# A change to a kernel

A Trainium2 kernel in Tile. Each change is traced through the code before it is run; then its result is given, and at the end why.

## The inputs

From the reference program:

~~~python
D_MODEL = 1024
BATCH = 1
SEQ = 1024
DEPTH = 1
POOL_WINDOWS = (2, 4, 8, 16)
N_POOL_GROUPS = len(POOL_WINDOWS)
POOL_GROUP_DIM = D_MODEL // 8
POOL_W = N_POOL_GROUPS * POOL_GROUP_DIM
FOX_HEADS = 8
FOX_HEAD_DIM = 64
FOX_W = FOX_HEADS * FOX_HEAD_DIM
Q_BLOCK = 128
OFF_POOL = 0
OFF_Q = OFF_POOL + POOL_W
OFF_K = OFF_Q + FOX_W
OFF_V = OFF_K + FOX_W
OFF_F = OFF_V + FOX_W
OFF_GP = OFF_F + FOX_HEADS
OFF_GF = OFF_GP + D_MODEL
IN_W = OFF_GF + D_MODEL
N_MEM = 256
X_HEADS = 4
X_HEAD_DIM = 128
X_W = X_HEADS * X_HEAD_DIM
D_FF = 2816
CONV_WIDTH = 3
RMS_EPS = 1e-6
kernel_name = "hybrid_pool_fox_memxattn_convffn"
_drawn_inputs = setup_inputs
def setup_inputs(seed: int = 0) -> dict:
    key = jax.random.key(seed)
    ks = jax.random.split(key, 32)
    L, D = DEPTH, D_MODEL
    f32 = jnp.float32
    def nrm(k, shape, fan_in):
        return jax.random.normal(k, shape, f32) * (fan_in ** -0.5)
    def gain(k):
        return 1.0 + 0.05 * jax.random.normal(k, (L, D), f32)
    b_forget = (jnp.linspace(1.0, 5.0, FOX_HEADS, dtype=f32)[None, :]
                + 0.1 * jax.random.normal(ks[5], (L, FOX_HEADS), f32))
    return {
        "x": jax.random.normal(ks[0], (BATCH, SEQ, D), f32),
        "mem": jax.random.normal(ks[1], (BATCH, N_MEM, D), f32),
        "mix_pre_g": gain(ks[2]),
        "mix_post_g": gain(ks[3]),
        "w_in": nrm(ks[4], (L, D, IN_W), D),
        "b_forget": b_forget,
        "pool_w": nrm(ks[6], (L, N_POOL_GROUPS, POOL_GROUP_DIM, POOL_GROUP_DIM), POOL_GROUP_DIM),
        "pool_scale": 1.0 + 0.1 * jax.random.normal(ks[7], (L, POOL_W), f32),
        "w_pool_br": nrm(ks[8], (L, POOL_W, D), POOL_W),
        "w_fox_br": nrm(ks[9], (L, FOX_W, D), FOX_W),
        "w_mix_out": nrm(ks[10], (L, D, D), D),
        "xa_pre_g": gain(ks[11]),
        "xa_post_g": gain(ks[12]),
        "mem_g": gain(ks[13]),
        "w_xq": nrm(ks[14], (L, D, X_W), D),
        "w_xkv": nrm(ks[15], (L, D, 2 * X_W), D),
        "w_xo": nrm(ks[16], (L, X_W, D), X_W),
        "ffn_pre_g": gain(ks[17]),
        "ffn_post_g": gain(ks[18]),
        "w_up": nrm(ks[19], (L, D, 2 * D_FF), D),
        "conv_w": nrm(ks[20], (L, CONV_WIDTH, 2 * D_FF), CONV_WIDTH),
        "conv_b": 0.01 * jax.random.normal(ks[21], (L, 2 * D_FF), f32),
        "w_down": nrm(ks[22], (L, D_FF, D), D_FF),
    }
def setup_inputs(seed=0):
    import zlib
    import numpy as np
    out = dict(_drawn_inputs(seed))
    spreads = {}
    factors = {'conv_b': 7.643}
    for name, (base, spread) in spreads.items():
        noise = np.random.default_rng([zlib.crc32(name.encode()), seed]).standard_normal(out[name].shape)
        drawn = base * np.exp(spread * noise) if base else spread * noise
        out[name] = __import__('jax').numpy.asarray(drawn.astype(out[name].dtype))
    for name, factor in factors.items():
        out[name] = (out[name] * factor).astype(out[name].dtype)
    return out
~~~

## The kernel

This version passes the check below.

~~~python
import math
from contextlib import ExitStack
import concourse.bass as bass
import concourse.tile as tile
from concourse import mybir
from concourse.masks import make_identity
from concourse._compat import with_exitstack
F32 = mybir.dt.float32
F32R = mybir.dt.float32r
BF16 = mybir.dt.bfloat16
AF = mybir.ActivationFunctionType
ALU = mybir.AluOpType
AX = mybir.AxisListType
P = 128
S = 1024
D = 1024
M = 256
NH = 8
DH = 64
XH = 4
FF = 2816
NJ = FF // P
KT = D // P
NT = S // P
EPS = 1e-6
NEG = -1e30
WINDOWS = (2, 4, 8, 16)
VF = 4 * DH + NH
@with_exitstack
def hybrid_kernel(ctx, tc, out, x, mem, gains, b_forget, w_fm, w_v0, w_v1, pool_w, pool_scale,
                  w_pool_br, w_fox_br, w_mix_out, w_xq, w_xk, w_xv, w_xo, w_up, conv_w, conv_b,
                  w_down):
    nc = tc.nc
    const = ctx.enter_context(tc.tile_pool(name="const", bufs=1))
    sm = ctx.enter_context(tc.tile_pool(name="sm", bufs=16))
    hp = ctx.enter_context(tc.tile_pool(name="hp", bufs=4))
    wp = ctx.enter_context(tc.tile_pool(name="wp", bufs=2))
    ap = ctx.enter_context(tc.tile_pool(name="ap", bufs=28))
    ps = ctx.enter_context(tc.tile_pool(name="ps", bufs=4, space=bass.MemoryType.PSUM))
    dram = ctx.enter_context(tc.tile_pool(name="dram", bufs=1, space=bass.MemoryType.DRAM))
    mix_post_g, mix_pre_g, xa_pre_g, xa_post_g, mem_g, ffn_pre_g, ffn_post_g = (
        gains[k] for k in ("mix_post", "mix_pre", "xa_pre", "xa_post", "mem", "ffn_pre", "ffn_post"))
    uid = [0]
    def nm(s):
        uid[0] += 1
        return f"{s}_{uid[0]}"
    def slot(shape=(P, 1024), dt=F32, s="a"):
        return ap.tile(list(shape), dt, tag="A", name=nm(s))
    def hslot(s="h"):
        return hp.tile([P, KT, 512], F32R, tag="H", name=nm(s))
    def small(cols=1, s="s"):
        return sm.tile([P, cols], F32, tag=f"s{cols}", name=nm(s))
    wide = [ps.tile([P, 1024], F32, tag=f"w{i}", name=f"wide{i}", bufs=1) for i in range(2)]
    banks = [ps.tile([P, 512], F32, tag=f"b{i}", name=f"bank{i}", bufs=1) for i in range(4)]
    rings = {}
    def ring(**kinds):
        rings.clear()
        for k, ids in kinds.items():
            rings[k] = [list(ids), 0]
    def bank(kind="q"):
        r = rings[kind]
        r[1] += 1
        return banks[r[0][(r[1] - 1) % len(r[0])]]
    wcount = [0]
    def wbank():
        wcount[0] += 1
        return wide[(wcount[0] - 1) % 2]
    def halves(w):
        return [w[:, :512], w[:, 512:]]
    ring(q=(0, 1, 2, 3))
    def f32(a):
        return a.bitcast(F32)
    def split(hi, lo, src):
        nc.scalar.activation(hi, src, AF.Copy)
        nc.vector.tensor_tensor(lo, src, f32(hi), ALU.subtract)
    def column_halves(k2, n):
        return w_mix_out[k2][:, :, n * 512:(n + 1) * 512]
    stream = [w_fm[4 + h] for h in range(NH)] + [w_fm[i] for i in (3, 2, 1, 0)]
    for first, br in ((12, w_pool_br), (20, w_fox_br)):
        for m in range(8):
            stream += [w_fm[first + m], br[m]]
    for half in range(2):
        stream += [column_halves(k2, n) for n in range(2) for k2 in range(4)]
    stream += [w_xk[i] for i in range(XH)] + [w_xv[i] for i in range(4)] + [w_xq[i] for i in range(XH)]
    for j in range(NJ):
        stream += [w_up[j], w_up[NJ + j]]
    stream += [w_down[j * P:(j + 1) * P, :] for n in (NJ, NJ - 4) for j in range(n)]
    issued, taken = [], [0]
    def issue():
        src = stream[len(issued)]
        cols = 1
        for d in src.shape[1:]:
            cols *= d
        raw = wp.tile([P, 1024], F32, tag="wr", name=nm("wr"))
        hi = wp.tile([P, 1024], F32R, tag="wh", name=nm("wh"))
        lo = wp.tile([P, 1024], F32R, tag="wl", name=nm("wl"))
        dst = raw[:, :cols]
        if len(src.shape) == 3:
            dst = dst.rearrange("p (k n) -> p k n", k=src.shape[1])
        nc.sync.dma_start(out=dst, in_=src)
        split(hi[:, :cols], lo[:, :cols], raw[:, :cols])
        issued.append((hi, lo))
    def wload():
        while len(issued) < min(taken[0] + 2, len(stream)):
            issue()
        taken[0] += 1
        return issued[taken[0] - 1]
    def mm3(o, lh, ll, rh, rl, start, stop):
        nc.tensor.matmul(o, lh, rh, start=start, stop=False)
        nc.tensor.matmul(o, lh, rl, start=False, stop=False)
        nc.tensor.matmul(o, ll, rh, start=False, stop=stop)
    ident = const.tile([P, P], F32, name="ident")
    make_identity(nc, ident)
    identb = const.tile([P, P], BF16, name="identb")
    nc.vector.tensor_copy(identb, ident)
    maskb = const.tile([P, P], BF16, name="maskb")
    nc.gpsimd.memset(maskb, 0.0)
    nc.gpsimd.affine_select(out=maskb, in_=maskb, compare_op=ALU.is_ge, fill=NEG, base=0,
                            pattern=[[-1, P]], channel_multiplier=1)
    mhalf = const.tile([P, 1], F32, name="mhalf")
    nc.gpsimd.memset(mhalf, -0.5)
    rcnt = const.tile([P, 16], F32, name="rcnt")
    for t in range(16):
        nc.gpsimd.memset(rcnt[:, t:t + 1], 1.0 / (t + 1))
    zf = const.tile([P, NT, NH], F32, name="zf")
    def gain_tile(g, eng=None):
        t = slot(s="g")
        (eng or nc.sync).dma_start(out=t, in_=g.partition_broadcast(P))
        return t
    def rstd_of(ss):
        ms = small()
        nc.gpsimd.tensor_scalar(ms, ss, 1.0 / D, EPS, ALU.mult, ALU.add)
        r = small()
        nc.gpsimd.tensor_tensor(r, ms, mhalf, ALU.pow)
        return r
    def norm_to(h, src, g):
        ss = small()
        nc.scalar.activation(h, src, AF.Square, accum_out=ss)
        r = rstd_of(ss)
        nc.vector.scalar_tensor_tensor(h, src, r, g, ALU.mult, ALU.mult)
    def transpose_pair(pair, dst, cols):
        for k2 in range(KT // 2):
            b = bank("q").rearrange("p (k t) -> p k t", k=2)
            for kk in range(2):
                for t in range(2):
                    nc.tensor.transpose(b[:, kk, t * P:(t + 1) * P],
                                        pair[t][:, (2 * k2 + kk) * P:(2 * k2 + kk + 1) * P], ident)
            hi, lo = dst(k2)
            split(hi, lo, b)
    def feature_major(w, hT, o, halves=(0, 1), nk=KT, off=0):
        wh, wl = w
        for k in range(nk):
            ks = slice((off + k) * P, (off + k + 1) * P)
            st, sp = k == 0, k == nk - 1
            for h in halves:
                nc.tensor.matmul(o[h], wh[:, ks], hT[h][0][:, k], start=st, stop=False)
            for h in halves:
                nc.tensor.matmul(o[h], wh[:, ks], hT[h][1][:, k], start=False, stop=False)
            for h in halves:
                nc.tensor.matmul(o[h], wl[:, ks], hT[h][0][:, k], start=False, stop=sp)
    h1 = [(hslot(), hslot()) for _ in range(2)]
    xr = [slot(s="x") for _ in range(3)]
    nc.sync.dma_start(out=xr[0], in_=x[:P, :])
    g = gain_tile(mix_pre_g, nc.scalar)
    nc.sync.dma_start(out=xr[1], in_=x[P:2 * P, :])
    hr = [slot(s="hn") for _ in range(4)]
    wv = [(slot(dt=F32R, s="wvh"), slot(dt=F32R, s="wvl")) for _ in range(4)]
    vt = [[slot((P, 2, 4, P), F32R, s="v") for _ in range(4)] for _ in range(2)]
    def load_wv(src, n):
        raws = [slot(s="wvr") for c in range(4)]
        for c in range(4):
            nc.sync.dma_start(out=raws[c][:, :2 * n], in_=src[c])
        for c in range(4):
            raw = raws[c]
            split(wv[c][0][:, :2 * n], wv[c][1][:, :2 * n], raw[:, :2 * n])
    def v_tile(t, half, n):
        hh, tt = h1[t // 4], slice((t % 4) * P, (t % 4 + 1) * P)
        o = wbank()
        for k in range(KT):
            wh, wl = (w[:, (k % 2) * n:(k % 2 + 1) * n] for w in wv[k // 2])
            mm3(o[:, :n], hh[0][:, k, tt], hh[1][:, k, tt], wh, wl, k == 0, k == KT - 1)
        ov = o[:, :256].rearrange("p (h d) -> p h d", d=DH)
        v = vt[half][t // 2][:, t % 2]
        split(v[:, :, :DH], v[:, :, DH:], ov)
        if half == 0:
            nc.vector.tensor_add(zf[:, t], o[:, 256:256 + NH], bf_bc)
    bf_bc = const.tile([P, NH], F32, name="bf_bc")
    nc.gpsimd.dma_start(out=bf_bc, in_=b_forget.partition_broadcast(P))
    psc = const.tile([P, 4], F32, name="psc")
    nc.gpsimd.dma_start(out=psc, in_=pool_scale)
    cwt = const.tile([P, 3, 2 * NJ], F32, name="cwt")
    nc.gpsimd.dma_start(out=cwt, in_=conv_w)
    cbt = const.tile([P, 2 * NJ], F32, name="cbt")
    nc.gpsimd.dma_start(out=cbt, in_=conv_b)
    for t in range(NT):
        xt, h = xr[t % 3], hr[t % 4]
        if t > 1:
            nc.sync.dma_start(out=xt, in_=x[t * P:(t + 1) * P, :])
        norm_to(h, xt, g)
        if t == 1:
            load_wv(w_v0, VF)
        if t % 2:
            half, c0 = t // 4, (t % 4 - 1) * P
            transpose_pair((hr[(t - 1) % 4], h),
                           lambda k2: tuple(h1[half][j][:, 2 * k2:2 * k2 + 2, c0:c0 + 256] for j in range(2)),
                           None)
            v_tile(t - 1, 0, VF)
            v_tile(t, 0, VF)
    def tiny(s):
        return sm.tile([P, NT * NH], F32, tag="tiny", name=nm(s), bufs=5)
    zz = zf.rearrange("p t h -> p (t h)")
    e_, s_, q_, d_, s2_ = (tiny(t) for t in ("e", "s", "q", "d", "s2"))
    m_ = e_
    nc.vector.scalar_tensor_tensor(d_, zz, -1.0, zz, ALU.mult, ALU.max)
    nc.scalar.activation(e_, d_, AF.Exp, scale=-1.0)
    nc.vector.tensor_scalar(d_, e_, 2.0, None, ALU.add)
    nc.vector.reciprocal(d_, d_)
    nc.vector.tensor_tensor(s_, e_, d_, ALU.mult)
    nc.vector.tensor_tensor(s2_, s_, s_, ALU.mult)
    nc.vector.tensor_scalar(q_, s2_, 1.0 / 17, None, ALU.mult)
    for k in range(7, 0, -1):
        nc.vector.scalar_tensor_tensor(q_, q_, 1.0 / (2 * k + 1), s2_, ALU.add, ALU.mult)
    nc.vector.scalar_tensor_tensor(q_, q_, 1.0, s_, ALU.add, ALU.mult)
    nc.vector.tensor_scalar(m_, zz, 0.0, None, ALU.min)
    lf = d_
    nc.vector.scalar_tensor_tensor(lf, q_, -2.0, m_, ALU.mult, ALU.add)
    lfv = lf.rearrange("p (t h) -> p t h", h=NH)
    cs = slot((P, S), F32R, s="cs")
    ct = slot((NH, S), F32, s="ct")
    qk = slot((P, 2, 512), F32R, s="qk")
    qksc = const.tile([P, 1], F32, name="qksc")
    nc.gpsimd.memset(qksc[:DH], DH ** -0.5)
    nc.gpsimd.memset(qksc[DH:], 1.0)
    on8 = slot((NH, 512), F32, s="on8")
    nc.gpsimd.memset(on8, 1.0)
    for hf in range(2):
        b = bank("q")
        for t in range(4):
            nc.tensor.transpose(b[:NH, t * P:(t + 1) * P], lfv[:, hf * 4 + t], ident)
        nc.vector.tensor_tensor_scan(ct[:, hf * 512:(hf + 1) * 512], on8, b[:NH], 0.0 if hf == 0 else ct[:, 511:512],
                                     ALU.mult, ALU.add)
    nc.vector.tensor_copy(cs[0:NH], ct)
    nc.vector.tensor_tensor(cs[32:32 + NH], ct, f32(cs[0:NH]), ALU.subtract)
    nc.vector.tensor_scalar(cs[64:64 + NH], f32(cs[0:NH]), -1.0, None, ALU.mult)
    nc.vector.tensor_scalar(cs[96:96 + NH], f32(cs[32:32 + NH]), -1.0, None, ALU.mult)
    load_wv(w_v1, 256)
    for t in range(NT):
        v_tile(t, 1, 256)
    qs = [slot((P, S), F32R, s="qs") for _ in range(2)]
    qe = [slot((P, S), F32R, s="qe") for _ in range(2)]
    kd = [slot((P, S), F32R, s="kd") for _ in range(2)]
    ke = [slot((P, S), F32R, s="ke") for _ in range(2)]
    pr = [slot(s="pr") for _ in range(2)]
    ptr = [[slot((P, 4, 256), F32R, s="pt") for _ in range(2)] for _ in range(3)]
    pcount, ptcount = [0], [0]
    o_raw = [None] * 4
    for j in range(2):
        nc.gpsimd.memset(f32(qe[j][DH:DH + 4]), 1.0)
        nc.gpsimd.memset(f32(ke[j][DH:DH + 4]), 1.0)
    ring(t=(0, 1), m=(2,), j=(3,))
    LEAD = 6
    def project(h):
        j = h % 2
        wh, wl = wload()
        for hf in range(2):
            c = slice(hf * 512, (hf + 1) * 512)
            b = bank("j")
            for k in range(KT):
                ks = slice(k * P, (k + 1) * P)
                mm3(b, wh[:, ks], wl[:, ks], h1[hf][0][:, k], h1[hf][1][:, k], k == 0, k == KT - 1)
                if k < KT - 1:
                    yield
            if hf == 0:
                nc.sync.dma_start(out=f32(qe[j][DH + 2:DH + 3]), in_=f32(cs[h:h + 1]))
                nc.sync.dma_start(out=f32(qe[j][DH + 3:DH + 4]), in_=f32(cs[32 + h:33 + h]))
                nc.sync.dma_start(out=f32(ke[j][DH:DH + 1]), in_=f32(cs[64 + h:65 + h]))
                nc.sync.dma_start(out=f32(ke[j][DH + 1:DH + 2]), in_=f32(cs[96 + h:97 + h]))
            qkh, qkl = qk[:, 0, :], qk[:, 1, :]
            nc.scalar.activation(qkh, b, AF.Copy, scale=qksc)
            nc.vector.scalar_tensor_tensor(qkl, b, qksc, f32(qkh), ALU.mult, ALU.subtract)
            for dst, src in ((qs[j][:DH, c], qkh[:DH]), (kd[j][:DH, c], qkh[DH:]), (qs[j][DH:, c], qkl[:DH]),
                             (kd[j][DH:, c], qkh[DH:]), (qe[j][:DH, c], qkh[:DH]), (ke[j][:DH, c], qkl[DH:])):
                nc.sync.dma_start(out=f32(dst), in_=f32(src))
            yield
    def softmax_rows(h, i, sums):
        j = h % 2
        n = (i + 1) * P
        qt = slice(i * P, (i + 1) * P)
        b = wbank()
        for c0 in range(0, n, 512):
            w = max(min(n - c0, 512), 256)
            bo = b[:, c0:c0 + w]
            nc.tensor.matmul(bo, qs[j][:, qt], kd[j][:, c0:c0 + w], start=True, stop=False)
            last = c0 + w >= n
            nc.tensor.matmul(bo, qe[j][:DH + 4, qt], ke[j][:DH + 4, c0:c0 + w], start=False, stop=not last)
            if last:
                nc.tensor.matmul(b[:, n - P:n], identb, maskb, start=False, stop=True)
        mx = small()
        nc.vector.tensor_reduce(mx, b[:, :n], AX.X, ALU.max, negate=True)
        pt = pr[pcount[0] % len(pr)]
        pcount[0] += 1
        nc.scalar.activation(pt[:, :n], b[:, :n], AF.Exp, bias=mx, accum_out=sums)
        return pt
    rd = dram.tile([NH // 2, 2, S], F32, name="rd")
    def normalise(hp_, sums):
        r = sm.tile([P, 2 * NT], F32, tag="rs", name=nm("rs"), bufs=2)
        nc.vector.reciprocal(r, sums.rearrange("p a t -> p (a t)"))
        b = bank("m")
        nc.tensor.transpose(b[:2 * NT, :P], r, ident)
        rt = sm.tile([2 * NT, P], F32, tag="rt", name=nm("rt"), bufs=1)
        nc.vector.tensor_copy(rt, b[:2 * NT, :P])
        nc.sync.dma_start(out=rd[hp_].rearrange("a (t p) -> (a t) p", p=P), in_=rt)
        rb = slot(s="rb")
        for a in range(2):
            nc.sync.dma_start(out=rb[a * DH:(a + 1) * DH], in_=rd[hp_, a].partition_broadcast(DH))
        nc.vector.tensor_mul(o_raw[hp_], o_raw[hp_], rb)
    def step(gen, n):
        for _ in range(n):
            next(gen, None)
    step(project(0), 99)
    us = {}
    def pool_inputs(gi):
        wh, wl = wload()
        us[gi] = slot(s="u")
        for hf in range(2):
            c = slice(hf * 512, (hf + 1) * 512)
            b = bank("j")
            for k in range(KT):
                ks = slice(k * P, (k + 1) * P)
                mm3(b, wh[:, ks], wl[:, ks], h1[hf][0][:, k], h1[hf][1][:, k], k == 0, k == KT - 1)
                if k < KT - 1:
                    yield
            nc.scalar.activation(us[gi][:, c], b, AF.Copy)
            yield
    fill = [project(h) for h in range(1, NH)] + [pool_inputs(3), pool_inputs(2)]
    filler = (u for f in fill for u in f)
    step(filler, LEAD)
    for h in range(NH):
        if h % 2 == 0:
            o_raw[h // 2] = slot(s="o")
            sums = sm.tile([P, 2, NT], F32, tag="sums", name=nm("sums"), bufs=2)
        for c in range(4):
            ng = c // 2 + 1
            pts = []
            for _ in range(ng):
                pts.append(ptr[ptcount[0] % 3])
                ptcount[0] += 1
            for j in range(2):
                nc.gpsimd.memset(f32(pts[-1][j][:, (2 * c + 1) % 4, :P]), 0.0)
            for i in (2 * c, 2 * c + 1):
                pt = softmax_rows(h, i, sums[:, h % 2, i:i + 1])
                step(filler, 2)
                qh = slice((i % 2) * P, (i % 2 + 1) * P)
                for g4 in range(ng):
                    ks = [k for k in range(4 * g4, 4 * g4 + 4) if k <= i]
                    b = bank("t").rearrange("p (k t) -> p k t", t=P)
                    for a, k in enumerate(ks):
                        nc.tensor.transpose(b[:, a], pt[:, k * P:(k + 1) * P], ident)
                    a = len(ks)
                    split(pts[g4][0][:, :a, qh], pts[g4][1][:, :a, qh], b[:, :a])
            o = bank("m")
            nk = 2 * c + 2
            for k in range(nk):
                v = vt[h // 4][k // 2][:, k % 2, h % 4]
                for j in range(2):
                    nc.tensor.matmul(o[:, :256], v, pts[k // 4][j][:, k % 4], start=k + j == 0,
                                     stop=k == nk - 1 and j == 1)
            dst = o_raw[h // 2][DH * (h % 2):DH * (h % 2) + DH, c * 256:(c + 1) * 256]
            t64 = sm.tile([DH, 256], F32, tag="t64", name=nm("t64"), bufs=2)
            nc.scalar.activation(t64, o[:DH, :256], AF.Copy)
            nc.vector.tensor_add(dst, t64, o[DH:, :256])
        if h % 2 == 1:
            normalise(h // 2, sums)
    ring(q=(0, 1), j=(2, 3))
    mixed = [(slot((P, S), F32R, s="mxh"), slot((P, S), F32R, s="mxl")) for _ in range(4)]
    pwh, pwl = (slot((P, 512), F32R, s="pw") for _ in range(2))
    pwr = slot(s="pwr")
    nc.sync.dma_start(out=pwr[:, :512], in_=pool_w)
    split(pwh, pwl, pwr[:, :512])
    def pooled(gi):
        win, u = WINDOWS[gi], us[gi]
        cur, sh = u, 1
        bufs = [slot(s="ws"), slot(s="ws")]
        lv = 0
        while sh < win:
            to = bufs[lv % 2]
            nc.vector.tensor_copy(to[:, :sh], cur[:, :sh])
            nc.vector.tensor_add(to[:, sh:], cur[:, sh:], cur[:, :S - sh])
            cur, sh, lv = to, sh * 2, lv + 1
        pld = bufs[lv % 2]
        nc.vector.scalar_tensor_tensor(pld[:, win - 1:], cur[:, win - 1:], 1.0 / win, u[:, win - 1:],
                                       ALU.mult, ALU.subtract)
        nc.vector.tensor_tensor(pld[:, :win - 1], cur[:, :win - 1], rcnt[:, :win - 1], ALU.mult)
        nc.vector.tensor_tensor(pld[:, :win - 1], pld[:, :win - 1], u[:, :win - 1], ALU.subtract)
        ph, pl = slot((P, S), F32R, s="ph"), slot((P, S), F32R, s="pl")
        split(ph, pl, pld)
        return ph, pl
    def mix_group(gi, pld):
        ph, pl = pld
        gs = slice(gi * P, (gi + 1) * P)
        for hf in range(2):
            c = slice(hf * 512, (hf + 1) * 512)
            b = bank()
            mm3(b, pwh[:, gs], pwl[:, gs], ph[:, c], pl[:, c], True, True)
            nc.scalar.activation(mixed[gi][0][:, c], b, AF.Copy, scale=psc[:, gi:gi + 1])
            nc.vector.scalar_tensor_tensor(mixed[gi][1][:, c], b, psc[:, gi:gi + 1], f32(mixed[gi][0][:, c]),
                                           ALU.mult, ALU.subtract)
    t1 = [slot(s="t1") for _ in range(8)]
    def gate():
        w = wload()
        og = wbank()
        feature_major(w, h1, halves(og))
        sg = slot(s="sg")
        nc.scalar.activation(sg, og, AF.Sigmoid)
        return sg
    def branch(m, sg, src, combine):
        br = wload()
        ob = [bank("q"), bank("q")]
        for k in range(4):
            ks = slice(k * P, (k + 1) * P)
            for hf in range(2):
                c = slice(hf * 512, (hf + 1) * 512)
                mm3(ob[hf], br[0][:, ks], br[1][:, ks], src[k][0][:, c], src[k][1][:, c], k == 0, k == 3)
        for hf in range(2):
            combine(m, slice(hf * 512, (hf + 1) * 512), sg, ob[hf])
    def put(m, c, sg, b):
        nc.vector.tensor_mul(t1[m][:, c], b, sg[:, c])
    def add(m, c, sg, b):
        nc.vector.tensor_mul(sg[:, c], b, sg[:, c])
        nc.vector.tensor_add(t1[m][:, c], t1[m][:, c], sg[:, c])
    step(filler, 99)
    pl3, pl2 = pooled(3), pooled(2)
    step(pool_inputs(1), 99)
    step(pool_inputs(0), 99)
    mix_group(3, pl3)
    pl1 = pooled(1)
    mix_group(2, pl2)
    pl0 = pooled(0)
    sg = gate()
    mix_group(1, pl1)
    mix_group(0, pl0)
    ring(q=(0, 1, 2, 3))
    for m in range(8):
        if m:
            sg = gate()
        branch(m, sg, mixed, put)
    ofox = []
    for j in range(4):
        hi, lo = slot((P, S), F32R, s="oh"), slot((P, S), F32R, s="ol")
        split(hi, lo, o_raw[j])
        ofox.append((hi, lo))
    for m in range(8):
        sg = gate()
        branch(m, sg, ofox, add)
        if m == 2:
            gm = gain_tile(mem_g)
            mT = [(slot((P, 4, M), F32R, s="mth"), slot((P, 4, M), F32R, s="mtl")) for _ in range(2)]
            mn = []
            for t in range(2):
                mt = slot(s="m")
                hm = slot(s="mn")
                nc.sync.dma_start(out=mt, in_=mem[t * P:(t + 1) * P, :])
                norm_to(hm, mt, gm)
                mn.append(hm)
        if m == 4:
            transpose_pair(mn, lambda k2: tuple(mT[k2 // 2][j][:, 2 * (k2 % 2):2 * (k2 % 2) + 2, :]
                                                for j in range(2)), None)
    x1d = dram.tile([S, D], F32, name="x1d")
    x2d = dram.tile([S, D], F32, name="x2d")
    def post_norm_add(yg, ss, xt):
        r = rstd_of(ss)
        nc.vector.scalar_tensor_tensor(xt, yg, r, xt, ALU.mult, ALU.add)
    def sum2(s2):
        s1 = small()
        nc.gpsimd.tensor_add(s1, s2[:, 0:1], s2[:, 1:2])
        return s1
    g_post, g_pre = gain_tile(mix_post_g), gain_tile(xa_pre_g)
    h2 = [(hslot(), hslot()) for _ in range(2)]
    msr = [slot((P, 2, 512), F32R, s="ms") for _ in range(2)]
    for half in range(2):
        c = slice(half * 512, (half + 1) * 512)
        ys = [slot(s="y") for _ in range(4)]
        s2s = [small(2, s="ss") for _ in range(4)]
        junk = slot((P, 512), s="junk")
        for n in range(2):
            acc = [h for w in wide for h in halves(w)] if n == 0 else banks
            for k2 in range(KT // 2):
                wh, wl = wload()
                for kk in range(2):
                    k = 2 * k2 + kk
                    msp = msr[k % 2]
                    split(msp[:, 0], msp[:, 1], t1[k][:, c])
                    ns = slice(kk * 512, (kk + 1) * 512)
                    for t in range(4):
                        tt = slice(t * P, (t + 1) * P)
                        mm3(acc[t], msp[:, 0, tt], msp[:, 1, tt], wh[:, ns], wl[:, ns], k == 0, k == KT - 1)
            for t in range(4):
                nc.scalar.activation(junk, acc[t], AF.Square, accum_out=s2s[t][:, n:n + 1])
                ns = slice(n * 512, (n + 1) * 512)
                nc.vector.tensor_mul(ys[t][:, ns], acc[t], g_post[:, ns])
        for t in range(4):
            tg = half * 4 + t
            xt = slot(s="xr")
            nc.sync.dma_start(out=xt, in_=x[tg * P:(tg + 1) * P, :])
            post_norm_add(ys[t], sum2(s2s[t]), xt)
            nc.sync.dma_start(out=x1d[tg * P:(tg + 1) * P, :], in_=xt)
            norm_to(ys[t], xt, g_pre)
            if t % 2:
                transpose_pair((ys[t - 1], ys[t]),
                               lambda k2: tuple(h2[half][j][:, 2 * k2:2 * k2 + 2, (t - 1) * P:(t + 1) * P]
                                                for j in range(2)), None)
    kx = [slot((P, XH, M), F32R, s="kx") for _ in range(2)]
    for h in range(XH):
        w = wload()
        b = wbank()
        for k in range(KT):
            ks = slice(k * P, (k + 1) * P)
            mh, ml = (mT[k // 4][j][:, k % 4] for j in range(2))
            mm3(b[:, :M], w[0][:, ks], w[1][:, ks], mh, ml, k == 0, k == KT - 1)
        split(kx[0][:, h], kx[1][:, h], b[:, :M])
    vx = [slot((P, 2, 512), F32R, s="vx") for _ in range(2)]
    acc = halves(wbank())
    for c in range(4):
        w = wload()
        for t in range(2):
            for kk in range(2):
                k = 2 * c + kk
                mh, ml = (mT[k // 4][j][:, k % 4, t * P:(t + 1) * P] for j in range(2))
                ns = slice(kk * 512, (kk + 1) * 512)
                mm3(acc[t], mh, ml, w[0][:, ns], w[1][:, ns], k == 0, k == KT - 1)
    for t in range(2):
        split(vx[0][:, t], vx[1][:, t], acc[t])
    scale = 1.0 / math.sqrt(P)
    xq = [[slot((P, 2, 512), F32R, s="xq") for _ in range(XH)] for _ in range(2)]
    def xquery(h):
        wh, wl = wload()
        o = halves(wbank())
        for k in range(KT):
            ks = slice(k * P, (k + 1) * P)
            for hf in range(2):
                mm3(o[hf], wh[:, ks], wl[:, ks], h2[hf][0][:, k], h2[hf][1][:, k], k == 0, k == KT - 1)
            if k < KT - 1:
                yield
        for hf in range(2):
            nc.scalar.activation(xq[hf][h][:, 0], o[hf], AF.Copy, scale=scale)
            nc.vector.scalar_tensor_tensor(xq[hf][h][:, 1], o[hf], scale, f32(xq[hf][h][:, 0]),
                                           ALU.mult, ALU.subtract)
        yield
    step(xquery(0), 99)
    step(xquery(1), 99)
    filler = (u for h in (2, 3) for u in xquery(h))
    woh, wol = hslot("woh"), hslot("wol")
    wohv, wolv = (w.rearrange("p k n -> p (k n)").rearrange("p (k n) -> p k n", k=4) for w in (woh, wol))
    def load_wo():
        for k in range(4):
            raw = wp.tile([P, 1024], F32, tag="wr", name=nm("wr"))
            nc.sync.dma_start(out=raw, in_=w_xo[k * P:(k + 1) * P, :])
            split(wohv[:, k], wolv[:, k], raw)
    h3 = [(hslot(), hslot()) for _ in range(2)]
    pxr = [slot((P, 2, 2, M), s="px") for _ in range(2)]
    pxn = [0]
    ring(s=(0, 1), t=(2,), a=(3,), q=(0, 1))
    def xscores(pair, t):
        half, tt = t // 4, slice((t % 4) * P, (t % 4 + 1) * P)
        px = pxr[pxn[0] // 2 % 2][:, pxn[0] % 2]
        pxn[0] += 1
        mx, sums, r = small(2), small(2), small(2)
        b = bank("s").rearrange("p (h m) -> p h m", h=2)
        for a in range(2):
            h = 2 * pair + a
            mm3(b[:, a], xq[half][h][:, 0, tt], xq[half][h][:, 1, tt], kx[0][:, h], kx[1][:, h], True, True)
        nc.vector.tensor_reduce(mx, b, AX.X, ALU.max, negate=True)
        for a in range(2):
            nc.scalar.activation(px[:, a], b[:, a], AF.Exp, bias=mx[:, a:a + 1], accum_out=sums[:, a:a + 1])
        nc.vector.reciprocal(r, sums)
        for a in range(2):
            nc.vector.tensor_scalar(px[:, a], px[:, a], r[:, a:a + 1], None, ALU.mult)
        return px
    def xtranspose(t, px, pT):
        qc = slice((t % 2) * P, (t % 2 + 1) * P)
        b = bank("t").rearrange("p (h m t) -> p h m t", h=2, m=2)
        for a in range(2):
            for mt in range(2):
                nc.tensor.transpose(b[:, a, mt], px[:, a, mt * P:(mt + 1) * P], ident)
        for a in range(2):
            split(pT[a][:, 0, :, qc], pT[a][:, 1, :, qc], b[:, a])
    def xvalues(pair, pT):
        ox = slot((P, 2, 2, 256), F32R, s="ox")
        for a in range(2):
            h = 2 * pair + a
            b = bank("a")[:, :256]
            hs = slice(h * P, (h + 1) * P)
            for mt in range(2):
                mm3(b, vx[0][:, mt, hs], vx[1][:, mt, hs], pT[a][:, 0, mt], pT[a][:, 1, mt], mt == 0, mt == 1)
            split(ox[:, a, 0], ox[:, a, 1], b)
        return ox
    def new_pT():
        return [slot((P, 2, 2, 256), F32R, s="pT") for _ in range(2)]
    pT0 = []
    for t in range(NT):
        px = xscores(0, t)
        step(filler, 2)
        if t % 2 == 0:
            pT0.append(new_pT())
        xtranspose(t, px, pT0[-1])
        if t == 3:
            load_wo()
    g_post, g_pre = gain_tile(xa_post_g), gain_tile(ffn_pre_g)
    junk = slot(s="junk")
    def xout(q4, ox):
        yr = []
        for t in range(2):
            tt = slice(t * P, (t + 1) * P)
            tg = 2 * q4 + t
            xt = slot(s="xr")
            nc.sync.dma_start(out=xt, in_=x1d[tg * P:(tg + 1) * P, :])
            y = slot(s="y")
            yr.append(y)
            b = wbank()
            for k in range(XH):
                for n in range(2):
                    ns = slice(n * 512, (n + 1) * 512)
                    o = ox[k // 2][:, k % 2]
                    mm3(b[:, ns], o[:, 0, tt], o[:, 1, tt], wohv[:, k, ns], wolv[:, k, ns], k == 0, k == 3)
            ss = small()
            nc.scalar.activation(junk, b, AF.Square, accum_out=ss)
            nc.vector.tensor_mul(y, b, g_post)
            post_norm_add(y, ss, xt)
            nc.sync.dma_start(out=x2d[tg * P:(tg + 1) * P, :], in_=xt)
            norm_to(y, xt, g_pre)
        return yr
    def xtrans(q4, yr):
        c0 = (q4 % 2) * 256
        transpose_pair(yr, lambda k2: tuple(h3[q4 // 2][j][:, 2 * k2:2 * k2 + 2, c0:c0 + 256] for j in range(2)), None)
    yrs = []
    pxs = [xscores(1, t) for t in (0, 1)]
    ox0 = [xvalues(0, pT0[0])]
    pT1 = new_pT()
    for t in (0, 1):
        xtranspose(t, pxs[t], pT1)
    for q4 in range(4):
        if q4 < 3:
            pxs = [xscores(1, 2 * q4 + 2 + t) for t in (0, 1)]
            ox0.append(xvalues(0, pT0[q4 + 1]))
        ox1 = xvalues(1, pT1)
        yrs.append(xout(q4, (ox0[q4], ox1)))
        if q4 < 3:
            pT1 = new_pT()
            for t in (0, 1):
                xtranspose(t, pxs[t], pT1)
        if q4 in (1, 2):
            xtrans(q4 - 1, yrs[q4 - 1])
    act = [slot(s="act") for _ in range(NJ)]
    cg = [slot(s="cg") for _ in range(2)]
    ring(q=(0, 1), u=(2, 3, 0, 1))
    def conv(dst, o, m, hf, zt):
        w0, w1, w2 = (cwt[:, i, m:m + 1] for i in range(3))
        b, d = o[hf], dst[:, hf * 512:(hf + 1) * 512]
        nc.scalar.activation(d, b, AF.Identity, bias=cbt[:, m:m + 1], scale=w2)
        nc.vector.scalar_tensor_tensor(d[:, 1:], b[:, :511], w1, d[:, 1:], ALU.mult, ALU.add)
        nc.vector.scalar_tensor_tensor(d[:, 2:], b[:, :510], w0, d[:, 2:], ALU.mult, ALU.add)
        if hf == 0:
            nc.vector.tensor_copy(zt, b[:, 510:512])
        else:
            nc.vector.scalar_tensor_tensor(d[:, 0:1], zt[:, 1:2], w1, d[:, 0:1], ALU.mult, ALU.add)
            nc.vector.scalar_tensor_tensor(d[:, 0:2], zt, w0, d[:, 0:2], ALU.mult, ALU.add)
    def conv_wide(dst, b, m):
        w0, w1, w2 = (cwt[:, i, m:m + 1] for i in range(3))
        nc.scalar.activation(dst, b, AF.Identity, bias=cbt[:, m:m + 1], scale=w2)
        nc.vector.scalar_tensor_tensor(dst[:, 1:], b[:, :S - 1], w1, dst[:, 1:], ALU.mult, ALU.add)
        nc.vector.scalar_tensor_tensor(dst[:, 2:], b[:, :S - 2], w0, dst[:, 2:], ALU.mult, ALU.add)
    for j in range(NJ):
        gt, ut = cg[j % 2], act[j]
        wg = wload()
        wu = wload()
        og = wbank()
        ou = [bank("u"), bank("u")]
        zt = small(2, s="zt")
        if j == 0:
            for hf in range(2):
                feature_major(wg, h3, halves(og), (hf,))
                feature_major(wu, h3, ou, (hf,))
                if hf == 0:
                    xtrans(2, yrs[2])
                    xtrans(3, yrs[3])
                conv(ut, ou, NJ + j, hf, zt)
            conv_wide(gt, og, j)
        else:
            feature_major(wg, h3, halves(og))
            conv_wide(gt, og, j)
            feature_major(wu, h3, ou)
            for hf in range(2):
                conv(ut, ou, NJ + j, hf, zt)
        nc.scalar.activation(gt, gt, AF.Gelu_apprx_tanh)
        nc.vector.tensor_mul(ut, ut, gt)
    g_post = gain_tile(ffn_post_g)
    junk = slot((P, 512), s="junk")
    asr = [slot((P, 2, 512), F32R, s="as") for _ in range(2)]
    LAST = 4
    wdl = [hslot("wd") for _ in range(2)]
    wdv = [w.rearrange("p k n -> p (k n)").rearrange("p (k n) -> p k n", k=LAST) for w in wdl]
    for half in range(2):
        c = slice(half * 512, (half + 1) * 512)
        acc = [halves(wide[0]), halves(wide[1]), banks[2:], banks[:2]]
        nk = NJ if half == 0 else NJ - LAST
        for j in range(nk):
            w = wload()
            sp = asr[j % 2]
            split(sp[:, 0], sp[:, 1], act[j][:, c])
            for t in range(4):
                tt = slice(t * P, (t + 1) * P)
                for n in range(2):
                    ns = slice(n * 512, (n + 1) * 512)
                    mm3(acc[t][n], sp[:, 0, tt], sp[:, 1, tt], w[0][:, ns], w[1][:, ns], j == 0, j == NJ - 1)
        sps = []
        if half == 1:
            for j in range(nk, NJ):
                raw = wp.tile([P, 1024], F32, tag="wr", name=nm("wr"))
                nc.sync.dma_start(out=raw, in_=w_down[j * P:(j + 1) * P, :])
                split(wdv[0][:, j - nk], wdv[1][:, j - nk], raw)
                sp = slot((P, 2, 512), F32R, s="asl")
                split(sp[:, 0], sp[:, 1], act[j][:, c])
                sps.append(sp)
        ys, s2s = [slot(s="y") for _ in range(4)], [small(2, s="ss") for _ in range(4)]
        for t in range(4):
            tt = slice(t * P, (t + 1) * P)
            for n in range(2):
                ns = slice(n * 512, (n + 1) * 512)
                for i, sp in enumerate(sps):
                    mm3(acc[t][n], sp[:, 0, tt], sp[:, 1, tt], wdv[0][:, i, ns], wdv[1][:, i, ns],
                        False, i == LAST - 1)
                nc.scalar.activation(junk, acc[t][n], AF.Square, accum_out=s2s[t][:, n:n + 1])
                nc.vector.tensor_mul(ys[t][:, ns], acc[t][n], g_post[:, ns])
        for t in range(4):
            tg = half * 4 + t
            xt = slot(s="xr")
            nc.sync.dma_start(out=xt, in_=x2d[tg * P:(tg + 1) * P, :])
            post_norm_add(ys[t], sum2(s2s[t]), xt)
            nc.sync.dma_start(out=out[tg * P:(tg + 1) * P, :], in_=xt)
def _chunks(w, cols):
    import numpy as np
    K = w.shape[0]
    w = w.reshape(K // P, P, w.shape[1] // P, P).transpose(2, 1, 0, 3)
    return np.ascontiguousarray(w.reshape(w.shape[0], P, K))
def kernel(**inputs):
    import numpy as np
    import concourse.bacc as bacc
    from concourse.bass_utils import run_bass_kernel_spmd
    a = {k: np.asarray(v) for k, v in inputs.items()}
    w_in = a["w_in"][0]
    order = list(range(512))
    for h in range(NH):
        order += list(range(512 + h * DH, 512 + (h + 1) * DH))
        order += list(range(1024 + h * DH, 1024 + (h + 1) * DH))
    order += list(range(2056, 4104))
    w_fm = _chunks(w_in[:, order], P)
    def rows2(w):
        n = w.shape[1]
        return np.ascontiguousarray(w.reshape(4, 2, P, n).transpose(0, 2, 1, 3).reshape(4, P, 2 * n))
    v0 = list(range(1536, 1792)) + list(range(2048, 2056))
    arrays = {
        "x": a["x"][0], "mem": a["mem"][0], "b_forget": a["b_forget"],
        "w_fm": w_fm, "w_v0": rows2(w_in[:, v0]), "w_v1": rows2(w_in[:, 1792:2048]),
        "pool_w": a["pool_w"][0].transpose(1, 0, 2).reshape(P, 512),
        "pool_scale": a["pool_scale"][0].reshape(4, P).T,
        "w_pool_br": _chunks(a["w_pool_br"][0], P), "w_fox_br": _chunks(a["w_fox_br"][0], P),
        "w_mix_out": a["w_mix_out"][0].reshape(4, 2, P, D).transpose(0, 2, 1, 3),
        "w_xq": _chunks(a["w_xq"][0], P),
        "w_xk": _chunks(a["w_xkv"][0][:, :512], P),
        "w_xv": rows2(a["w_xkv"][0][:, 512:]),
        "w_xo": a["w_xo"][0],
        "w_up": _chunks(a["w_up"][0], P),
        "conv_w": a["conv_w"][0].reshape(3, 2 * NJ, P).transpose(2, 0, 1),
        "conv_b": a["conv_b"][0].reshape(2 * NJ, P).T,
        "w_down": a["w_down"][0],
    }
    gnames = ("mix_pre", "mix_post", "xa_pre", "xa_post", "mem", "ffn_pre", "ffn_post")
    for n in gnames:
        arrays["g_" + n] = a[n + "_g"]
    nc = bacc.Bacc("TRN2", target_bir_lowering=False, num_devices=1)
    feeds, args = {}, {}
    for n, v in arrays.items():
        v = np.ascontiguousarray(v)
        feeds["in_" + n] = v
        args[n] = nc.dram_tensor("in_" + n, v.shape, F32, kind="ExternalInput").ap()
    out = nc.dram_tensor("out", (S, D), F32, kind="ExternalOutput").ap()
    gains = {n: args.pop("g_" + n) for n in gnames}
    for n in gnames:
        gains[n] = gains[n].rearrange("a d -> (a d)")
    args["b_forget"] = args["b_forget"].rearrange("a d -> (a d)")
    with tile.TileContext(nc) as tc:
        hybrid_kernel(tc, out, gains=gains, **args)
    r = run_bass_kernel_spmd(nc, [feeds], core_ids=[0])
    return r.results[0]["out"].reshape(1, S, D)
~~~

## The check

Each version is built for the chip and then run in the instruction-level simulator with its race detector on. The run must end, and the outputs must be finite and agree with the reference within bounds. A version can fail by a data race, a semaphore race, a deadlock, NaN or inf, wrong values, a read of memory that it has not written, or a refusal by the build. The simulator fills memory that was never written with NaN and refuses most reads of bytes that still belong to an earlier tile. Tile gives a tile its slot at its first write; tiles of one tag take their slots in the order in which the code first writes them, while other ready work may be reordered; a deadlock over slots is found when the kernel is built.

## Change 1, to the kernel above

~~~diff
--- before.py
+++ after.py
@@ -86,6 +86,8 @@
         stream += [w_up[j], w_up[NJ + j]]
     stream += [w_down[j * P:(j + 1) * P, :] for n in (NJ, NJ - 4) for j in range(n)]
     issued, taken = [], [0]
+    def in_order(dma):
+        tc.keep_in_program_order(dma)
     def issue():
         src = stream[len(issued)]
         cols = 1
@@ -97,7 +99,9 @@
         dst = raw[:, :cols]
         if len(src.shape) == 3:
             dst = dst.rearrange("p (k n) -> p k n", k=src.shape[1])
-        nc.sync.dma_start(out=dst, in_=src)
+        dma = nc.sync.dma_start(out=dst, in_=src)
+        if len(issued) < 2:
+            in_order(dma)
         split(hi[:, :cols], lo[:, :cols], raw[:, :cols])
         issued.append((hi, lo))
     def wload():
@@ -160,16 +164,17 @@
                 nc.tensor.matmul(o[h], wl[:, ks], hT[h][0][:, k], start=False, stop=sp)
     h1 = [(hslot(), hslot()) for _ in range(2)]
     xr = [slot(s="x") for _ in range(3)]
-    nc.sync.dma_start(out=xr[0], in_=x[:P, :])
-    g = gain_tile(mix_pre_g, nc.scalar)
-    nc.sync.dma_start(out=xr[1], in_=x[P:2 * P, :])
+    in_order(nc.sync.dma_start(out=xr[0], in_=x[:P, :]))
+    g = slot(s="g")
+    in_order(nc.sync.dma_start(out=g, in_=mix_pre_g.partition_broadcast(P)))
+    in_order(nc.sync.dma_start(out=xr[1], in_=x[P:2 * P, :]))
     hr = [slot(s="hn") for _ in range(4)]
     wv = [(slot(dt=F32R, s="wvh"), slot(dt=F32R, s="wvl")) for _ in range(4)]
     vt = [[slot((P, 2, 4, P), F32R, s="v") for _ in range(4)] for _ in range(2)]
     def load_wv(src, n):
         raws = [slot(s="wvr") for c in range(4)]
         for c in range(4):
-            nc.sync.dma_start(out=raws[c][:, :2 * n], in_=src[c])
+            in_order(nc.sync.dma_start(out=raws[c][:, :2 * n], in_=src[c]))
         for c in range(4):
             raw = raws[c]
             split(wv[c][0][:, :2 * n], wv[c][1][:, :2 * n], raw[:, :2 * n])
@@ -195,7 +200,7 @@
     for t in range(NT):
         xt, h = xr[t % 3], hr[t % 4]
         if t > 1:
-            nc.sync.dma_start(out=xt, in_=x[t * P:(t + 1) * P, :])
+            in_order(nc.sync.dma_start(out=xt, in_=x[t * P:(t + 1) * P, :]))
         norm_to(h, xt, g)
         if t == 1:
             load_wv(w_v0, VF)
@@ -206,6 +211,7 @@
                            None)
             v_tile(t - 1, 0, VF)
             v_tile(t, 0, VF)
+    load_wv(w_v1, 256)
     def tiny(s):
         return sm.tile([P, NT * NH], F32, tag="tiny", name=nm(s), bufs=5)
     zz = zf.rearrange("p t h -> p (t h)")
@@ -243,7 +249,6 @@
     nc.vector.tensor_tensor(cs[32:32 + NH], ct, f32(cs[0:NH]), ALU.subtract)
     nc.vector.tensor_scalar(cs[64:64 + NH], f32(cs[0:NH]), -1.0, None, ALU.mult)
     nc.vector.tensor_scalar(cs[96:96 + NH], f32(cs[32:32 + NH]), -1.0, None, ALU.mult)
-    load_wv(w_v1, 256)
     for t in range(NT):
         v_tile(t, 1, 256)
     qs = [slot((P, S), F32R, s="qs") for _ in range(2)]
@@ -697,6 +702,10 @@
     junk = slot((P, 512), s="junk")
     asr = [slot((P, 2, 512), F32R, s="as") for _ in range(2)]
     LAST = 4
+    def residual(tg):
+        xt = slot(s="xr")
+        nc.sync.dma_start(out=xt, in_=x2d[tg * P:(tg + 1) * P, :])
+        return xt
     wdl = [hslot("wd") for _ in range(2)]
     wdv = [w.rearrange("p k n -> p (k n)").rearrange("p (k n) -> p k n", k=LAST) for w in wdl]
     for half in range(2):
@@ -704,6 +713,8 @@
         acc = [halves(wide[0]), halves(wide[1]), banks[2:], banks[:2]]
         nk = NJ if half == 0 else NJ - LAST
         for j in range(nk):
+            if half == 1 and j == 12:
+                xts = [residual(4 + t) for t in range(4)]
             w = wload()
             sp = asr[j % 2]
             split(sp[:, 0], sp[:, 1], act[j][:, c])
@@ -733,8 +744,7 @@
                 nc.vector.tensor_mul(ys[t][:, ns], acc[t][n], g_post[:, ns])
         for t in range(4):
             tg = half * 4 + t
-            xt = slot(s="xr")
-            nc.sync.dma_start(out=xt, in_=x2d[tg * P:(tg + 1) * P, :])
+            xt = xts[t] if half else residual(t)
             post_norm_add(ys[t], sum2(s2s[t]), xt)
             nc.sync.dma_start(out=out[tg * P:(tg + 1) * P, :], in_=xt)
 def _chunks(w, cols):
~~~

### Trace

1. The diff, hunk by hunk.
 - `in_order(dma)` is a new helper that passes an instruction to `tc.keep_in_program_order`.
 - `issue()` keeps its DMA into `raw` (tag `wr`, 2 slots). The first two calls also go to `in_order`.
 - Start: the loads of `xr[0]`, `g`, `xr[1]` are ordered. `g` leaves the scalar queue for sync, and its tile now comes from `slot(s="g")`.
 - `load_wv`: the four raw loads are ordered (tag `A`, 28 slots).
 - The `x` loads for t = 2..7 are ordered.
 - `load_wv(w_v1, 256)` moves up, from after the `cs` writes to before the `tiny` section. It touches `wv`, four raw slots of `A`, and the ACT and DVE streams.
 - `residual(tg)` is new: one `A` slot and a DMA from `x2d`.
 - At half 1, j = 12, four residual loads are made early. The epilogue takes `xts[t]` or `residual(t)`.

2. Operands of the `g` load. `g = slot(s="g")` is [128, 1024] F32, and the source is `mix_pre_g.partition_broadcast(P)`. `gain_tile` formed the same pair. It is a plain F32 copy with no cast and no transpose, and the Trainium skill allows plain loads from SP. A broadcast source may repeat; only destinations may not. The outermost dimension of the tile is 128 partitions. The first reader is `norm_to(h, xt, g)` at t = 0, after the write in program order, so a tracked dependency covers it.

3. Does the ordering chain contain a cycle? In program order it reads: x0, g, x1, then at t = 1 four `w_v0` raws, x2..x7, four `w_v1` raws, then `wr` 0 and 1.
 - x3 goes into `xr[0]`, last read by the t = 0 norm, which precedes it. x4 goes into `xr[1]`, read at t = 1. x5 goes into `xr[2]`, read at t = 2. x7 goes into `xr[1]`, read at t = 4.
 - The `w_v1` raws are new tiles and need only free slots.
 - `wr` 0 and 1 come from `step(project(0), 99)`, where `taken` is 0 and `wload` issues two. They are the first tiles of a two-slot tag and wait for no release.
 - Every added edge points forward in program order, as data edges do. A cycle would need a slot whose release lies later in the program than the claim. Steps 4 and 5 count that.

4. Slots of tag `A` at the start, in first-write order.
 - By the `w_v0` raws: xr0, g, xr1, hr0, hr1 make 5, plus 4 raws = 9, plus 8 `wv` = 17.
 - The t = 1 `v_tile` calls write `vt[0][0]`: 18, still counting the raws. Next come xr2, hr2, hr3 and `vt[0][1..3]`: 24 even if the raws count as held.
 - Moved load: even with nothing released except the first raws, 20 live plus 4 new is 24. With xr, g and hr released after t = 7 it is 8 `wv` + 4 `vt` + 4 raws = 16.
 - Then `cs`, `ct`, `qk`, `on8` make at most 20, and `vt[1]` takes 4 more = 24. All claims stay within 28 with no forward release needed.

5. Does the moved load overwrite weights still needed? The split writes `wv[c][0][:, :512]` and `wv[c][1][:, :512]`. The last readers of the old contents are the matmuls of `v_tile(6, 0, VF)` and `v_tile(7, 0, VF)`, inside the t = 7 trip and before the moved call. They are tracked write-after-read accesses on the same tiles. Those matmuls wait for `wbank` evacuations made of earlier instructions, so the splits waiting on ACT and DVE cannot block them. `v_tile(t, 1, 256)` reads columns (k % 2)·256 up to 512, all written by the new load. Nothing between the old and new place reads `wv`: the softplus chain uses `zf` and `tiny`, and the scan uses `lfv`, `ct` and `on8`. The suspicion ends there.

6. The `zf` chain. `nc.vector.tensor_add(zf[:, t], o[:, 256:256 + NH], bf_bc)` runs only for half 0, before the moved load. The moved load changes neither `zf` nor a PSUM bank. The DVE splits standing in front of `scalar_tensor_tensor(d_, zz, ...)` wait on raws and matmuls that do not depend on `d_`. No loop arises.

7. Names in the last part. `residual` is defined before `for half in range(2)`. `xts` is bound when `half == 1 and j == 12`. In half 1, nk = 22 − 4 = 18, so j = 12 occurs once. In half 0, `xts[t] if half else residual(t)` evaluates only `residual(t)`, and tg = t there. In half 1, xts[t] holds row block 4 + t, which equals tg. Indices agree.

8. Who writes `x2d` rows 512..1023? `xout(q4, ...)` stores tg = 2·q4 + t for q4 = 2 and 3, giving tg 4..7, before the FFN. The new loads come later in program order, and the DRAM tile belongs to a pool, so the read-after-write wait is generated. Two DMAs on one engine are not ordered by the queue according to the Trainium skill; the completion wait supplies the order. Nothing rewrites `x2d`.

9. Slots of `A` in the final loops. In half 0: 22 `act`, `g_post`, 2 `asr` = 25, and `junk` at the epilogue = 26. `ys[0]` and `ys[1]` fill 28. `ys[2]` and `ys[3]` need two releases. The half 1 splits for j = 0 and 1 read `act[0]` and `act[1]` for the last time and wait only for `asr` readers of half 0, j = 20 and 21, so both slots come free. This tight spot precedes j = 12 in first-write order, and the diff leaves its claims unchanged.
 After `ys[3]` all accumulators are evacuated, so the j = 0 and 1 matmuls of half 1 run and `act[2]`, `act[3]` follow; the half 0 `xr` tiles get their slots.

10. Could the four early residuals starve that spot or a later one? First writes within a tag go in code order: half 0 ys, half 0 xr, then the new `xts`, then `asl`, then half 1 `ys`. So the new tiles cannot take a slot ahead of half 0's epilogue. At j = 12, acts 0..11 are finished: 10 acts + 4 fixed + 4 `xts` = 18. At the `asl` tiles, acts 12..17 are gone: 4 + 4 + 4 + 4 = 16. With half 1 `ys`, at most 20. Holding the half 0 ys and xr too while they drain gives at most 26 at j = 12, below 28. No claim waits on itself.

11. Write of `xt` in half 1. `post_norm_add` updates `xts[t]` in place after the load, then the store to `out` reads it. The four tiles are distinct, so none is shared. The arithmetic is the same, and all 1024 columns are loaded.

12. The helper `tc.keep_in_program_order` is defined outside the printed lines; its body cannot be checked. Its argument is what `nc.sync.dma_start` returns, always on one engine, so even ordering by completion would only delay.

13. Weighing. The riskiest new accesses are the four early `x2d` loads in a pool filled to 28; first-write order places them after half 0's claims, and the count at j = 12 is at most 26. The overwrite of `wv` closes on the tracked reads of `v_tile(7, 0, VF)`. No fault was found on any schedule; what remains is the unseen helper. The forecast is a pass.

Verdict before the run: it passes the check (chance of passing: 88 in 100).

### Result

The version passed the check.

## Why change 1 passed

A near version deadlocked:

~~~text
DeadlockException: Deadlock detected!
Tile wh_1022_10534 (needed by I-10537, InstActivation from kernel.py::74) is waiting for a slot of tag 'wh' of pool 'wp' (bufs=2); all of that tag's slots are held by wh_1019_10502, wh_992_10406.
[cut]
~~~

From that version to this one:

~~~diff
--- before.py
+++ after.py
@@ -703,4 +703,8 @@
     asr = [slot((P, 2, 512), F32R, s="as") for _ in range(2)]
     LAST = 4
+    def residual(tg):
+        xt = slot(s="xr")
+        nc.sync.dma_start(out=xt, in_=x2d[tg * P:(tg + 1) * P, :])
+        return xt
     wdl = [hslot("wd") for _ in range(2)]
     wdv = [w.rearrange("p k n -> p (k n)").rearrange("p (k n) -> p k n", k=LAST) for w in wdl]
@@ -710,4 +714,6 @@
         nk = NJ if half == 0 else NJ - LAST
         for j in range(nk):
+            if half == 1 and j == 12:
+                xts = [residual(4 + t) for t in range(4)]
             w = wload()
             sp = asr[j % 2]
@@ -728,7 +734,4 @@
                 sps.append(sp)
         ys, s2s = [slot(s="y") for _ in range(4)], [small(2, s="ss") for _ in range(4)]
-        xts = [slot(s="xr") for _ in range(4)]
-        for t in range(4):
-            nc.sync.dma_start(out=xts[t], in_=x2d[(half * 4 + t) * P:(half * 4 + t + 1) * P, :])
         for t in range(4):
             tt = slice(t * P, (t + 1) * P)
@@ -741,5 +744,6 @@
                 nc.vector.tensor_mul(ys[t][:, ns], acc[t][n], g_post[:, ns])
         for t in range(4):
-            tg, xt = half * 4 + t, xts[t]
+            tg = half * 4 + t
+            xt = xts[t] if half else residual(t)
             post_norm_add(ys[t], sum2(s2s[t]), xt)
             nc.sync.dma_start(out=out[tg * P:(tg + 1) * P, :], in_=xt)
~~~

The deciding point is tag `A` (28 slots) at the epilogue of half 0 in the down projection. Live there are 22 `act`, `g_post` and 2 `asr`, 25 in all. `junk` and four `ys` make 30. The half 1 splits for j = 0 and 1 need only the `asr` readers of j = 20 and 21, so they free `act[0]` and `act[1]`: 30 − 2 = 28, an exact fit. `act[2]` cannot go before all accumulators are evacuated, which needs `ys[3]`.

What keeps it right is `xt = xts[t] if half else residual(t)`, which first writes the half 0 residuals after every `ys`.

The near version wrote four `xts` before `junk` and `ys`: 25 + 4 + 1 + 4 = 34, less 2 is 32, over 28. Its message names `wh`, the visible end of that cycle. Counting names from `issue()` and the epilogue (24 between `wl_993` and `wr_1018`), `wh_992` and `wh_1019` are the half 1 weights for j = 0 and 1, and `wh_1022` is j = 2. Their matmuls wait for the evacuation. The printed part of the message does not name tag `A`; that link follows from the count. The deciding rule, slots given at first write in code order within a tag, is stated by the check.

The trace in hindsight. The forecast was right. Step 9 decided it: 25 held, `junk` to 26, two `ys` to 28, and two releases for the others, which recounts exactly. Step 10 adds that the early residuals come later in first-write order, with at most 26 at j = 12; 18 plus 8 draining tiles confirms it. Step 12 rested on the unprinted body of `tc.keep_in_program_order`; the pass settles that doubt for the build and simulator, while its effect on a chip is not run.

To carry over. When a prefetch moves a tile's first write ahead of an epilogue in a nearly full tag, recount that tag in first-write order, subtracting only releases that do not themselves wait for that epilogue.
